# A change to a kernel

A Trainium2 kernel in raw Bass. Each change is traced through the code before it is run; then its result is given, and at the end why.

## The inputs

From the reference program:

~~~python
D_MODEL = 1024
BATCH = 1
SEQ = 256
DEPTH = 2
POOL_WINDOWS = (2, 4, 8, 16)
POOL_GROUP = 128
POOL_WIDTH = POOL_GROUP * len(POOL_WINDOWS)
ATTN_HEADS = 8
HEAD_DIM = 64
ATTN_WIDTH = ATTN_HEADS * HEAD_DIM
MOBA_BLOCK = 256
MOBA_TOPK = 3
Q_CHUNK = 64
RNN_BLOCKS = 10
RNN_BLOCK = 128
RNN_WIDTH = RNN_BLOCKS * RNN_BLOCK
RNN_CONV = 4
RG_C = 8.0
D_FF = 2816
FFN_CONV = 3
EPS = 1e-6
NEG_INF = -1e30
N_EVEN = (DEPTH + 1) // 2
N_ODD = DEPTH // 2
N_MIXERS = 2
N_SSD_LAYERS = (DEPTH + N_MIXERS - 1) // N_MIXERS
N_MLA_LAYERS = DEPTH // N_MIXERS
N_SUBLAYERS = 3
FFN_RES_WEIGHT = 0.5
NORM_EPS = 1e-6
SSD_EXPAND = 2
D_INNER = SSD_EXPAND * D_MODEL
SSD_HEAD_DIM = 64
SSD_HEADS = D_INNER // SSD_HEAD_DIM
SSD_GROUPS = 8
SSD_HEADS_PER_GROUP = SSD_HEADS // SSD_GROUPS
SSD_STATE = 128
SSD_CONV = 5
SSD_CHUNK = 128
SSD_CONV_CH = D_INNER + 2 * SSD_GROUPS * SSD_STATE
SSD_IN = D_INNER + SSD_CONV_CH + 2 * SSD_HEADS
SSD_NORM_GROUP = D_INNER // SSD_GROUPS
MLA_HEADS = 16
def setup_inputs(seed=0):
    out = dict(first_inputs(seed))
    for name, value in second_inputs(seed + 1).items():
        if name != "x":
            out[name + "_2"] = value
    return out
def setup_inputs(seed=0):
    import zlib
    import numpy as np
    out = dict(_drawn_inputs(seed))
    spreads = {}
    factors = {'pa_q_gain': 4.872,
     'pa_k_gain': 5.288,
     'rg_conv_b': 2.82,
     'rg_b_a': 8.0,
     'rg_b_x': 8.0,
     'ffn_conv_b': 4.939,
     'ssd_conv_b_2': 7.462,
     'ssd_d_2': 8.0,
     'ssd_norm_g_2': 3.054,
     'mla_q_norm_g_2': 8.0,
     'mla_kv_norm_g_2': 7.453,
     'mla_q_head_g_2': 8.0,
     'mla_k_head_g_2': 8.0}
    for name, (base, spread) in spreads.items():
        noise = np.random.default_rng([zlib.crc32(name.encode()), seed]).standard_normal(out[name].shape)
        drawn = base * np.exp(spread * noise) if base else spread * noise
        out[name] = jnp.asarray(drawn.astype(out[name].dtype))
    for name, factor in factors.items():
        out[name] = (out[name] * factor).astype(out[name].dtype)
    return out
~~~

## The kernel

This version passes the check below. Parts that the changes do not touch are left out, as marked.

~~~python
from contextlib import ExitStack
import numpy as np
import concourse.bass as bass
from concourse import mybir
F32 = mybir.dt.float32
F32R = mybir.dt.float32r
I32 = mybir.dt.int32
BF16 = mybir.dt.bfloat16
ALU = mybir.AluOpType
ACT = mybir.ActivationFunctionType
AX = mybir.AxisListType
P = 128
T = 256
D = 1024
KD = D // P
# ... lines 16 to 18 left out
RAW = 4
SPLIT = 2
HALF = SLAB // 2
RNN = 10
HEADS1, HD1 = 8, 64
SSD_H, SSD_G = 32, 8
# ... lines 25 to 30 stand in the diff
          ("g00_up", 22), ("g00_down", 11), ("ssd_in", 25), ("ssd_out", 8),
          ("g01_up", 22), ("g01_down", 11), ("g10_up", 22), ("g10_down", 11),
          ("mla_in", 3), ("mla_uq", 4), ("mla_ukv", 2), ("mla_out", 4),
# ... lines 34 to 38 left out
NSLABS = _n
SLABS = dict(STAGES)
UPS = ["pa_in", "f0_up", "rg_in", "f1_up", "g00_up", "ssd_in", "g01_up", "g10_up",
       "mla_in", "g11_up"]
EV0, OD0, _e, _o = {}, {}, 0, 0
for _name in UPS:
    EV0[_name], OD0[_name] = _e, _o
    _e += (SLABS[_name] + 1) // 2
    _o += SLABS[_name] // 2
# ... lines 48 to 84 left out
class Steps:
    def __init__(self, eng, sem):
        self.eng, self.sem, self.n, self.off = eng, sem, 0, None
    def put(self, ins):
        ins.then_inc(self.sem, 1)
        self.n += 1
        return self.n
    def wait(self, n):
        self.eng.wait_ge(self.sem, n if self.off is None else self.off + n)
    def link(self, ins):
        self.wait(self.put(ins))
    def enter(self, i, per):
        self.start, self.per, self.off = self.n, per, i * per
    def leave(self, times):
        assert self.n - self.start == self.per, (self.n - self.start, self.per)
        self.n, self.off = self.start + times * self.per, None
def plus(a, i, k):
    return a if i is None else i * k + a
def build(nc, x, slabs, par, con, tab, small, cvec, pos, wmod, out):
    with ExitStack() as ctx:
        def sb(name, shape, dt=F32):
            return ctx.enter_context(nc.sbuf_tensor(name, shape, dt))
        def sem(name):
            return ctx.enter_context(nc.semaphore(name))
        def over(name, shape, dt, at):
            return nc.alloc_sbuf_tensor_at(name, shape, dt, offset=at)
        raw = sb("raw", [P, RAW, SLAB])
        hi = sb("hi", [P, SPLIT, SLAB], F32R)
        lo = sb("lo", [P, SPLIT, SLAB], F32R)
        X = sb("X", [P, KD, T])
        XH = sb("XH", [P, KD, T], F32R)
        XL = sb("XL", [P, KD, T], F32R)
        hh_at = (nc.sbuf_base + 31) // 32 * 32
        HH = sb("HH", [P, KF, T], F32R)
        hl_at = (nc.sbuf_base + 31) // 32 * 32
        HL = sb("HL", [P, KF, T], F32R)
        A1 = sb("A1", [P, 16, T])
        A2 = sb("A2", [P, 16, T])
# ... lines 123 to 132 stand in the diff
        R = sb("R", [P, 2 * T])
        c4 = sb("c4", [P, 4 * RNN])
        tiny = sb("tiny", [P, 256])
        zero = sb("zero", [1, P], BF16)
        CS = sb("CS", [P, T])
        acr = sb("acr", [P, T], F32R)
        cols = sb("cols", [P, 4, 64])
        identr = sb("identr", [P, P], F32R)
        selr = sb("selr", [P, 64], F32R)
        maskr = sb("maskr", [P, 2 * P], F32R)
# ... lines 143 to 145 left out
        XS = over("XS", [P, 16, T], F32, hh_at)
# ... lines 147 to 158 left out
        UP = over("UP", [P, 3, 4, PAD + T], F32, hh_at)
        VRAW = over("VRAW", [P, 4, T], F32, hl_at)
        CAT1 = over("CAT1", [P, KD, T], F32, hl_at + 4 * T * 4)
        bank = [ctx.enter_context(nc.psum_tensor(f"bank{b}", [P, 512], F32)) for b in range(8)]
        names = """par_loaded late_loaded hi_ready lo_ready slab_used even_evacuated odd_evacuated
# ... lines 164 to 170 stand in the diff
            rg_arg rg_root silu_ready dt_z dt_u dt_log exponents_ready xs_turn xs_turned
            col_turn cols_ready cb_ready expo_ready decay_ready mt_ready y_ready yz_ready
            ysq_ready ysum_ready ysum_kept yroot_ready ydiag_ready yspread_ready yn_ready
            yh_ready decay_made lat_kept lat_sum lat_root lat_hi pe_scaled rope_summed
            mq_kept mq_sum mq_var mq_root mq_ready mk_kept mk_sum mk_var mk_root mk_diag
# ... lines 176 to 182 stand in the diff
            at = COL[name] + k
            return PAR[:, at:at + 1] if i is None else PAR[:, bass.ds(i * step + at, 1)]
        def col_span(name, w, k=0):
            return PAR[:, COL[name] + k:COL[name] + k + w]
# ... lines 187 to 192 left out
        def _(sp):
            sp.dma_start(X[:], x).then_inc(q["par_loaded"], 16)
            sp.dma_start(CN[:], con).then_inc(q["par_loaded"], 16)
            sp.dma_start(PAR[:], par).then_inc(q["par_loaded"], 16)
            def load(k, n, i=None):
                sp.wait_ge(q["lo_ready"], plus(2 * (n - RAW + 1), i, 2 * RAW))
                src = slabs[n] if i is None else slabs[i * RAW + n]
                sp.dma_start(raw[:, k, :], src).then_inc(raw_loaded[k], 16)
            for n in range(RAW):
                sp.dma_start(raw[:, n, :], slabs[n]).then_inc(raw_loaded[n], 16)
            loops = (NSLABS - RAW) // RAW
# ... lines 204 to 208 left out
            for k in range(4):
                sp.wait_ge(q["resid_ready"], RESID["g11_down"] + 2 * k + 2)
                sp.dma_start(out[:, 2 * k:2 * k + 2, :], X[:, 2 * k:2 * k + 2, :]).then_inc(q["out_stored"], 16)
            sp.wait_ge(q["out_stored"], 64)
        @block.tensor
        def _(pe):
# ... lines 215 to 221 left out
            def up_slab(stage, s, i=None):
                n = N0[stage] + s
                if s >= 4 or i is not None:
                    e, v = up_count(stage, s)
                    pe.wait_ge(e, plus(v - 2, i, 2))
                for m in range(2):
                    pe.wait_ge(q["lo_ready"], plus(2 * n + m + 1, i, 8))
# ... lines 229 to 241 left out
            def up_stage(stage, preps, between=None):
                loops = SLABS[stage] // 4 - 1 if SLABS[stage] >= 16 and between is None else 0
# ... lines 244 to 254 left out
            def down_slab(stage, s, i=None):
                n = N0[stage] + s
                pe.wait_ge(q["h_ready"], plus(HID[stage] + s + 1, i, 4))
                for kk in range(2):
                    pe.wait_ge(q["lo_ready"], plus(2 * n + kk + 1, i, 8))
# ... lines 260 to 268 left out
            def down_stage(stage, before=None):
                pe.wait_ge(q["h_ready"], HID[stage] + 1)
                for b in range(4, 8):
                    mm(bank[b][:, 0:2], zero[:, :], zero[:, 0:2], start=True, stop=False,
                       skip_group_check=True)
                loops = SLABS[stage] // 4 if SLABS[stage] > 8 else 0
                if loops:
                    with pe.Fori(0, loops) as i:
                        for s in range(4):
                            down_slab(stage, s, i)
                for s in range(4 * loops, SLABS[stage] - 1):
                    if before is not None:
                        before(s)
                    down_slab(stage, s)
                s = SLABS[stage] - 1
                n = N0[stage] + s
                pe.wait_ge(q["h_ready"], HID[stage] + s + 1)
                pe.wait_ge(q["lo_ready"], 2 * n + 2)
                for m in range(KD):
                    for kk in range(2):
                        last = three(bank[4 + m // 2][:, m % 2 * T:(m % 2 + 1) * T], n, kk * KD + m,
                                     HH[:, 2 * s + kk, :], HL[:, 2 * s + kk, :], start=False)
                    if m % 2 and m < KD - 1:
                        last.then_inc(q["pair_summed"], 1)
                last.then_inc(q["slab_used"], 1)
# ... lines 294 to 346 left out
            pe.wait_ge(q["zero_ready"], 1)
# ... lines 348 to 403 left out
            def ssd_between(s):
# ... lines 405 to 409 left out
                if s == 22:
                    pe.wait_ge(q["exponents_ready"], 1)
                    pe.wait_ge(q["xs_turned"], 8)
                    for v in range(4):
                        src = S[0:64, 2048 + (v // 2) * T + v % 2 * P:2048 + (v // 2) * T + v % 2 * P + P]
# ... lines 415 to 560 left out
            for r in range(4):
                j, half = r % 2, r // 2
# ... lines 563 to 580 left out
        def _(act):
            f = nc.scalar.activation
            def split_hi(n, i=None):
                if n >= NSLABS:
                    return
                act.wait_ge(raw_loaded[n % RAW], plus(16 * (n // RAW + 1), i, 16))
                if n >= SPLIT:
                    act.wait_ge(q["slab_used"], plus(n - SPLIT + 1, i, 4))
# ... lines 589 to 591 left out
            def down_stage(stage, between={}):
                loops = SLABS[stage] // 4 if SLABS[stage] > 8 and not between else 0
                if loops:
                    with act.Fori(0, loops) as i:
                        for s in range(4):
                            split_hi(N0[stage] + s + 2, i)
                for s in range(4 * loops, SLABS[stage] - 1):
                    split_hi(N0[stage] + s + 2)
                    if s in between:
                        between[s]()
            norms = [0]
            def norm(stage, layer=0, shift=None, bank_of_sums=3, then=None):
# ... lines 604 to 617 left out
                for kt in range(KD):
# ... lines 619 to 621 left out
                    else:
                        f(XH[:, kt, :], S[:, kt * T:(kt + 1) * T], ACT.Identity,
                          bias=MOD[:, 72 * layer + shift + kt:72 * layer + shift + kt + 1]).then_inc(q["xh_ready"], 1)
                if then is not None:
                    f(tiny[:, 61:62], tiny[:, 60:61], then)
            def conv_ffn(stage, layer):
                def pair(p, i=None):
                    b = p % 2
                    for side in range(2):
                        n = N0[stage] + 2 * p + side
                        split_hi(n + 2, i)
                        act.wait_ge(q["slab_used"], plus(n + 1, i, 4))
                        if side == 0 and p >= 2:
                            act.wait_ge(q["h_ready"], plus(HID[DOWN[stage]] + p - 1, i, 2))
                        for m in range(2):
                            k = 2 * p + m + 22 * side
                            last = f(S[:, b * 1024 + side * 512 + m * T:b * 1024 + side * 512 + (m + 1) * T],
                                     bank[n % 4][:, m * T:(m + 1) * T], ACT.Identity,
                                     scale=col(f"fconv{layer}", 88 + k, i, 4),
# ... lines 641 to 643 left out
                    act.wait_ge(e, plus(v, i, 2))
# ... lines 645 to 652 left out
            def gated_ffn(stage):
                def pair(p, i=None):
                    b = p % 2
                    n = N0[stage] + 2 * p
                    split_hi(n + 2, i)
                    act.wait_ge(q["slab_used"], plus(n + 1, i, 4))
                    if p >= 2:
                        act.wait_ge(q["h_ready"], plus(HID[DOWN[stage]] + p - 1, i, 2))
                    f(S[:, 2048 + b * 512:2560 + b * 512], bank[n % 4][:, :],
                      ACT.Silu).then_inc(evacuated[0], 1)
                    split_hi(n + 3, i)
                pair(0)
                pair(1)
                with act.Fori(0, 4) as i:
                    pair(2, i)
                    pair(3, i)
                pair(10)
            def attention(done, heads, scale, scores, cat, pairs):
                def exps(h):
# ... lines 672 to 674 left out
                    for j in range(2):
                        at = h % 2 * 512 + j * T
                        last = f(S[:, at:at + T], scores(h, j), ACT.Exp, scale=scale(h, j),
                                 bias=tiny[:, h % 2 * 8 + 2 + j:h % 2 * 8 + 3 + j],
                                 accum_out=tiny[:, h % 2 * 8 + 4 + j:h % 2 * 8 + 5 + j])
# ... lines 680 to 701 left out
            act.wait_ge(q["zero_ready"], 1)
# ... lines 703 to 705 left out
            f(cond[:, :], cond[:, :], ACT.Silu).then_inc(q["cond_ready"], 1)
# ... lines 707 to 732 left out
            for g in range(4):
                last = f(CAT1[:, g, :], bank[6 + g // 2][:, g % 2 * T:(g % 2 + 1) * T], ACT.Copy,
                         scale=col("pool_scale", g))
# ... lines 736 to 743 left out
            def softplus_1():
                f(tiny[:, 20:30], col_span("lam", 10), ACT.Abs).then_inc(q["act_steps"], 1)
                act.wait_ge(q["act_steps"], 2)
                f(tiny[:, 20:30], tiny[:, 20:30], ACT.Exp, scale=-1.0).then_inc(q["decay_z"], 1)
                f(tiny[:, 50:51], col("a_log"), ACT.Exp).then_inc(q["decay_z"], 1)
            def softplus_2():
# ... lines 750 to 753 left out
            def gate_tanhs(s):
# ... lines 755 to 757 left out
                f(S[:, 512 + s % 2 * T:512 + (s % 2 + 1) * T], bank[4 + s % 2][:, T:2 * T], ACT.Tanh,
                  scale=0.5, bias=c4[:, 3 * RNN + s:3 * RNN + s + 1]).then_inc(q["it_ready"], 1)
            act.wait_ge(q["c4_ready"], 1)
            for s in range(RNN):
# ... lines 762 to 767 left out
                f(S[:, s % 2 * T:(s % 2 + 1) * T], bank[n % 4][:, T:2 * T], ACT.Identity,
                  scale=col("rconv", 30 + s), bias=col("rconvb", s)).then_inc(q["lin_ready"], 1)
# ... lines 770 to 773 left out
            for s in range(RNN):
                at = 1024 + s * T
                f(S[:, at:at + T], A1[:, s, :], ACT.Tanh, scale=c4[:, s:s + 1],
                  bias=c4[:, s:s + 1]).then_inc(q["act_steps"], 1)
                act.wait_ge(q["act_steps"], 2 + RNN + s + 1)
                f(A1[:, s, :], A1[:, s, :], ACT.Exp, scale=c4[:, RNN + s:RNN + s + 1],
# ... lines 780 to 784 left out
            down_stage("rg_out")
            norm("f1_up", then=ACT.Gelu_apprx_tanh)
            conv_ffn("f1_up", 1)
            down_stage("f1_down")
            act.wait_ge(q["mod_ready"], 1)
            norm("g00_up", 0, 0, then=ACT.Silu)
            gated_ffn("g00_up")
            def rope_table():
# ... lines 793 to 798 stand in the diff
                act.wait_ge(e, v)
                dst = (A2 if s < 8 else XS)[:, 2 * (s % 8):2 * (s % 8) + 2, :]
                f(dst, S[:, s % 2 * 512:(s % 2 + 1) * 512].rearrange("p (a t) -> p a t", a=2),
                  ACT.Silu).then_inc(q["silu_ready"], 1)
            for s in range(25):
# ... lines 804 to 806 left out
                if s < 16:
                    if s >= 2:
                        act.wait_ge(q["silu_ready"], s - 1)
                    for m in range(2):
                        last = f(S[:, s % 2 * 512 + m * T:s % 2 * 512 + (m + 1) * T],
                                 bank[n % 4][:, m * T:(m + 1) * T], ACT.Identity,
                                 scale=col("sconv", 64 + 2 * s + m), bias=col("sconvb", 2 * s + m))
# ... lines 814 to 823 left out
                if s == 17:
# ... lines 825 to 827 left out
                    f(S[0:64, 2304:2560], S[0:64, 2304:2560], ACT.Exp, scale=-1.0).then_inc(q["dt_z"], 1)
# ... lines 829 to 836 left out
            for h in range(SSD_H):
# ... lines 838 to 847 left out
                f(E[:, 1, :], E[:, 1, :], ACT.Copy, scale=cols[:, 0, h:h + 1])
                f(E[:, 2, :], E[:, 2, :], ACT.Copy, scale=cols[:, 1, 32 + h:33 + h]).then_inc(q["decay_ready"], 1)
# ... lines 850 to 854 left out
            f(tiny[:, 80:96], tiny[:, 64:80], ACT.Sqrt, scale=1.0 / 256, bias=tiny[:, 59:60]).then_inc(q["yroot_ready"], 1)
            for g in range(SSD_G):
# ... lines 857 to 869 stand in the diff
                split_hi(n + 2)
                act.wait_ge(q["slab_used"], n + 1)
                two = bank[n % 4][:, :].rearrange("p (a t) -> p a t", a=2)
                for t in (2 * s, 2 * s + 1):
                    g = col("mqn", t) if t < 3 else col("mkn", t - 3) if t < 5 else col("mkh")
                    last = f(A1[:, t, :], two[:, t % 2, :], ACT.Copy, scale=g)
# ... lines 876 to 886 left out
            f(tiny[:, 116:118], bank[4][:, 0:2], ACT.Sqrt, scale=1.0 / 384, bias=tiny[:, 59:60])
            f(tiny[:, 118:120], bank[4][:, 2:4], ACT.Sqrt, scale=1.0 / 256, bias=tiny[:, 59:60])
            f(R[64:P, 0:T], bank[5][64:P, 0:T], ACT.Sqrt, scale=1.0 / 256,
              bias=tiny[64:P, 59:60]).then_inc(q["lat_root"], 1)
            for u in range(8):
# ... lines 892 to 900 left out
                src = bank[u // 2 % 2 * 2 + u % 2]
                f(S[:, u % 2 * 512:u % 2 * 512 + 512], src[:, :], ACT.Square)
                f(S[:, 1024 + u % 2 * 512:1536 + u % 2 * 512], src[:, :], ACT.Copy,
                  scale=col("mqh")).then_inc(q["mq_kept"], 1)
# ... lines 905 to 907 left out
            for u in range(8):
# ... lines 909 to 914 left out
                src = bank[u % 4]
                f(S[0:64, u % 4 * 512:u % 4 * 512 + 512], src[0:64, :], ACT.Square)
                f(KH[0:64, 2 * u:2 * u + 2, :], src[0:64, :].rearrange("p (a t) -> p a t", a=2), ACT.Copy,
                  scale=PAR[0:64, COL["mkh"]:COL["mkh"] + 1])
                f(A1[64:P, 2 * u:2 * u + 2, :], src[64:P, :].rearrange("p (a t) -> p a t", a=2),
# ... lines 920 to 928 left out
                      lambda p: A1[:, p, :], HEADS1 // 2)
            act.wait_ge(q["head_kept"], 12)
# ... lines 931 to 936 stand in the diff
        @block.vector
        def _(dve):
            v = nc.vector
            step = Steps(dve, q["vec_steps"])
            stt = v.scalar_tensor_tensor
            def two(ap, a=2):
                return ap.rearrange("p (a t) -> p a t", a=a)
            def split_lo(n, i=None, halves=(0, 1)):
                if n >= NSLABS:
                    return
                for h in halves:
                    dve.wait_ge(q["hi_ready"], plus(2 * n + h + 1, i, 8))
# ... lines 949 to 956 stand in the diff
                            split_lo(N0[stage] + s + 2, i)
                for s in range(4 * loops, SLABS[stage] - 2):
# ... lines 959 to 964 stand in the diff
                    last = v.tensor_tensor(S[:, 0:2 * T], S[:, 0:2 * T], S[:, 2 * pair * T:2 * (pair + 1) * T],
                                           ALU.add)
# ... lines 967 to 969 left out
            def residual(stage, gate=None, more=True):
                following = N0[stage] + SLABS[stage]
                if stage in HID:
                    split_lo(following, halves=(0,))
                for k in range(4):
                    if k == 3 and more:
                        fold_squares(norms[0])
                    if stage in HID:
# ... lines 978 to 980 left out
                        else:
                            dve.wait_ge(q["slab_used"], N0[stage] + SLABS[stage])
# ... lines 983 to 988 left out
                    if gate is None and k < 3:
                        v.tensor_tensor(X[:, 2 * k:2 * k + 2, :], two(bank[b][:, :]), X[:, 2 * k:2 * k + 2, :],
                                        ALU.add).then_inc(q["resid_ready"], 2)
                    elif gate is None:
                        for m in (6, 7):
                            v.tensor_tensor(X[:, m, :], bank[b][:, m % 2 * T:(m % 2 + 1) * T], X[:, m, :],
                                            ALU.add).then_inc(q["resid_ready"], 1)
                    else:
                        for m in (2 * k, 2 * k + 1):
                            stt(out=X[:, m, :], in0=bank[b][:, m % 2 * T:(m % 2 + 1) * T],
                                scalar=GT[:, gate + m:gate + m + 1], in1=X[:, m, :],
                                op0=ALU.mult, op1=ALU.add).then_inc(q["resid_ready"], 1)
                split_lo(following, halves=(1,))
            norms = [0]
            def norm(stage, gain=None, shift=None):
# ... lines 1004 to 1011 left out
                def rest(kt):
                    dve.wait_ge(q["xh_ready"], 8 * k + kt + 1)
                    high = XH[:, kt, :].bitcast(F32)
                    if shift is None:
                        last = v.tensor_tensor(XL[:, kt, :], S[:, kt * T:(kt + 1) * T], high, ALU.subtract)
                    else:
                        last = stt(out=XL[:, kt, :], in0=S[:, kt * T:(kt + 1) * T],
                                   scalar=MOD[:, shift + kt:shift + kt + 1], in1=high,
                                   op0=ALU.add, op1=ALU.subtract)
                    last.then_inc(q["x_ready"], 1)
                for kt in range(KD):
                    g = col(gain, kt) if shift is None else MG[:, gain + kt:gain + kt + 1]
                    stt(out=S[:, kt * T:(kt + 1) * T], in0=X[:, kt, :], scalar=g, in1=bank[4][:, 0:T],
                        op0=ALU.mult, op1=ALU.mult).then_inc(q["scaled_ready"], 1)
                    if kt >= 2:
                        rest(kt - 2)
# ... lines 1028 to 1047 stand in the diff
                          (HH[:, bass.ds(i * 4 + at, 2), :], HL[:, bass.ds(i * 4 + at, 2), :]))
                step.link(made)
                step.link(v.tensor_copy(hh, two(buf)))
                v.tensor_tensor(hl, two(buf), hh.bitcast(F32), ALU.subtract).then_inc(q["h_ready"], 1)
            def conv_ffn(stage, layer, gelus):
                def pair(p, i=None):
                    b = p % 2
                    for side in range(2):
                        n = N0[stage] + 2 * p + side
                        split_lo(n + 2, i)
                        dve.wait_ge(q["lin_ready"], plus(LIN[stage] + 2 * p + side + 1, i, 4))
                        marks = []
                        for tap in (1, 2):
                            for m in range(2):
# ... lines 1062 to 1066 left out
                                last = stt(out=z, in0=bank[n % 4][:, m * T:(m + 1) * T - tap],
                                           scalar=col(f"fconv{layer}", (2 - tap) * 44 + k, i, 4), in1=z,
                                           op0=ALU.mult, op1=ALU.add)
# ... lines 1070 to 1072 left out
                    dve.wait_ge(q["gelu_ready"], plus(gelus + p + 1, i, 2))
                    e, val = up_count(stage, 2 * p)
                    dve.wait_ge(e, plus(val, i, 2))
# ... lines 1076 to 1080 left out
                with dve.Fori(0, 4) as i:
                    step.enter(i, 12)
                    pair(2, i)
# ... lines 1084 to 1090 stand in the diff
                    split_lo(n + 2, i)
                    split_lo(n + 3, i)
                    e, val = up_count(stage, 2 * p)
                    dve.wait_ge(e, plus(val, i, 2))
                    dve.wait_ge(q["slab_used"], plus(n + 2, i, 4))
                    buf = S[:, 3072 + b * 512:3584 + b * 512]
                    made = v.tensor_tensor(buf, S[:, 2048 + b * 512:2560 + b * 512], bank[(n + 1) % 4][:, :],
                                           ALU.mult)
                    step.link(made)
                    at = 2 * p
                    hh, hl = ((HH[:, at:at + 2, :], HL[:, at:at + 2, :]) if i is None else
                              (HH[:, bass.ds(i * 4 + at, 2), :], HL[:, bass.ds(i * 4 + at, 2), :]))
                    v.tensor_copy(hh, two(buf)).then_inc(evacuated[1], 1)
# ... lines 1104 to 1109 stand in the diff
                    step.enter(i, 2)
                    gated_pair(2, i)
                    gated_pair(3, i)
                    step.leave(4)
                gated_pair(10)
            def attention(done, heads, scale=None, slopes=None):
                def maxima(h):
                    dve.wait_ge(q["scores_ready"], done + h + 1)
                    if slopes is None:
                        s = two(bank[h % 2][:, :])
                    else:
# ... lines 1121 to 1123 left out
                        step.link(stt(out=buf, in0=DIST, scalar=slopes[h] / scale, in1=bank[h % 2][:, :],
                                      op0=ALU.mult, op1=ALU.add))
# ... lines 1126 to 1131 left out
                    else:
                        v.tensor_scalar(t[:, 2:4], t[:, 0:2], -scale, None, ALU.mult).then_inc(q["shift_ready"], 1)
# ... lines 1134 to 1162 left out
            v.memset(zero[:, :], 0.0).then_inc(q["zero_ready"], 1)
# ... lines 1164 to 1176 left out
            for s in range(8):
                split_lo(s + 2)
                if 3 <= s <= 6:
                    dve.wait_ge(q["qk_sum"], s - 2)
                    at = 2048 + (s - 3) * 512
                    step.link(v.tensor_scalar(S[:, at:at + 512], bank[1 + s][:, :], 1.0 / HD1, EPS,
                                              ALU.mult, ALU.add))
# ... lines 1184 to 1192 left out
            def softplus_1():
                dve.wait_ge(q["decay_z"], 2)
                v.tensor_scalar(u, z, 1.0, None, ALU.add).then_inc(q["decay_u"], 1)
            def softplus_2():
                dve.wait_ge(q["decay_l"], 1)
                step.link(v.tensor_scalar(c4[:, 30:40], col_span("lam", 10), -1.0, None, ALU.mult))
                step.link(log1p_rest(z, u, lg, c4[:, 0:10], c4[:, 30:40], c4[:, 20:30]))
                v.tensor_scalar(c4[:, 10:20], c4[:, 20:30], -4.0, None, ALU.mult)
# ... lines 1201 to 1207 stand in the diff
                t = S[:, 512 + s % 2 * T:512 + (s % 2 + 1) * T]
                dve.wait_ge(q["it_ready"], s + 1)
                step.link(v.tensor_scalar(t, t, 0.5, 0.5, ALU.mult, ALU.add))
                v.tensor_tensor(IX[:, s, :], t, S[:, s % 2 * T:(s % 2 + 1) * T], ALU.mult).then_inc(q["ix_ready"], 1)
            for s in range(RNN):
# ... lines 1213 to 1215 left out
                for tap in (1, 2, 3):
                    zt = S[:, s % 2 * T + tap:(s % 2 + 1) * T]
                    last = stt(out=zt, in0=bank[n % 4][:, T:2 * T - tap], scalar=col("rconv", (3 - tap) * 10 + s),
                               in1=zt, op0=ALU.mult, op1=ALU.add)
# ... lines 1220 to 1225 left out
            for s in range(RNN):
# ... lines 1227 to 1229 left out
                stt(out=th, in0=sq, scalar=1.0, in1=th, op0=ALU.add, op1=ALU.mult).then_inc(q["rg_arg"], 1)
            dve.wait_ge(q["ix_ready"], RNN)
            for s in range(RNN):
# ... lines 1233 to 1235 left out
                step.link(v.tensor_tensor_scan(IX[:, s, :], a, th, 0.0, ALU.mult, ALU.add))
# ... lines 1237 to 1240 left out
                    last.then_inc(q["h_ready"], 1)
            down_stage("rg_out")
# ... lines 1243 to 1253 stand in the diff
                step.link(v.tensor_scalar(R[:, 0:T], CS[:, :], con_mat("phase", 1), 1.0 / TWO_PI, ALU.add, ALU.mult))
                step.link(v.tensor_scalar(R[:, 0:T], R[:, 0:T], ROUND, None, ALU.add))
                step.link(v.tensor_scalar(R[:, 0:T], R[:, 0:T], -ROUND, None, ALU.add))
            def angles_2():
                for part in TURN:
                    step.link(stt(out=CS[:, :], in0=R[:, 0:T], scalar=-part, in1=CS[:, :], op0=ALU.mult, op1=ALU.add))
                step.link(v.tensor_scalar(CS[:, :], CS[:, :], con_mat("phase", 1), None, ALU.add))
                v.tensor_scalar(CS[:, :], CS[:, :], 3.1415925, -3.1415925, ALU.min, ALU.max).then_inc(q["angle_ready"], 1)
            def rope_table():
# ... lines 1263 to 1269 stand in the diff
                n = N0["ssd_in"] + s
                split_lo(n + 2)
                if s < 16:
                    dve.wait_ge(q["lin_ready"], LIN["ssd_in"] + s + 1)
                    marks = [0, 0]
                    for k, d in ((0, 2), (1, 1), (3, -1), (4, -2)):
                        for m in range(2):
                            base = s % 2 * 512 + m * T
                            src = bank[n % 4][:, m * T:(m + 1) * T]
                            if d > 0:
                                zt, src = S[:, base + d:base + T], src[:, 0:T - d]
                            else:
                                zt, src = S[:, base:base + T + d], src[:, -d:T]
                            if k:
                                step.wait(marks[m])
                            last = stt(out=zt, in0=src, scalar=col("sconv", 32 * k + 2 * s + m), in1=zt,
                                       op0=ALU.mult, op1=ALU.add)
# ... lines 1287 to 1294 left out
                if s == 17:
                    dve.wait_ge(q["dt_z"], 1)
                    v.tensor_scalar(S[0:64, 2560:2816], S[0:64, 2304:2560], 1.0, None,
                                    ALU.add).then_inc(q["dt_u"], 1)
# ... lines 1299 to 1360 left out
            for g in range(SSD_G):
# ... lines 1362 to 1364 left out
                for k in (2 * g, 2 * g + 1):
                    last = stt(out=A1[:, k, :], in0=A1[:, k, :], scalar=col("snorm", k), in1=bank[g % 4][:, 0:T],
# ... lines 1367 to 1369 left out
                    group_rest(g - 1)
            group_rest(SSD_G - 1)
# ... lines 1372 to 1384 stand in the diff
                split_lo(N0["mla_in"] + s + 2)
            for k in range(5):
# ... lines 1387 to 1394 left out
            step.link(stt(out=tiny[:, 124:128], in0=tiny[:, 120:124], scalar=1.0 / 96, in1=tiny[:, 120:124],
# ... lines 1396 to 1426 left out
            for s in range(2):
# ... lines 1428 to 1432 left out
                v.tensor_tensor(heads_of(raw_k, 8), heads_of(raw_k, 8), per_head(112, 8),
                                ALU.add).then_inc(q["mk_var"], 1)
# ... lines 1435 to 1446 left out
            for r in range(4):
                j, half = r % 2, r // 2
                dve.wait_ge(q["mv_turn"], r + 1)
                v.tensor_scalar(VT2[:, j, half * 512:(half + 1) * 512], bank[r][:, :], tiny[:, 122 + j:123 + j],
# ... lines 1451 to 1455 left out
            gated_ffn("g11_up")
            down_stage("g11_down")
            residual("g11_down", 40, more=False)
        @block.gpsimd
        def _(pool):
            g = nc.gpsimd
            step = Steps(pool, q["pool_steps"])
            step.link(g.memset(UP[:, :, :, 0:PAD], 0.0))
            pool.dma_start(cond[:, :], cvec).then_inc(q["cond_loaded"], 16)
            pool.dma_start(posi[:, :], pos).then_inc(q["late_loaded"], 16)
# ... lines 1466 to 1472 stand in the diff
            src = UP[:, 0]
            for lvl in range(4):
                w = 1 << lvl
                dst = UP[:, 1 + lvl % 2]
                prev = src if lvl == 0 else UP[:, 1 + (lvl - 1) % 2]
                if lvl == 0:
                    step.link(g.tensor_tensor(dst[:, :, PAD:], prev[:, :, PAD:], prev[:, :, PAD - w:PAD - w + T], ALU.add))
                else:
                    step.link(g.tensor_tensor(dst[:, lvl:, PAD:], prev[:, lvl:, PAD:],
                                              prev[:, lvl:, PAD - w:PAD - w + T], ALU.add))
            pool.wait_ge(q["late_loaded"], 16 * 4)
            for gi in range(4):
                own = UP[:, 1 + gi % 2, gi, PAD:]
# ... lines 1486 to 1520 stand in the diff
    m = w.shape[1] // P
    t = w.reshape(KD, P, m, P).transpose(2, 1, 0, 3).reshape(m // 2, 2, P, KD * P)
    return t.transpose(0, 2, 1, 3).reshape(m // 2, P, SLAB)
def _down_slabs(w):
    k = w.shape[0] // P
    return w.reshape(k // 2, 2, P, D).transpose(0, 2, 1, 3).reshape(k // 2, P, SLAB)
# ... lines 1527 to 1626 left out
~~~

## The check

Each version is built for the chip and then run in the instruction-level simulator with its race detector on. The run must end, and the outputs must be finite and agree with the reference within bounds. A version can fail by a data race, a semaphore race, a deadlock, NaN or inf, wrong values, a read of memory that it has not written, or a refusal by the build. The simulator fills memory that was never written with NaN and refuses most reads of bytes that still belong to an earlier tile.

## Change 1, to the kernel above

~~~diff
--- before.py
+++ after.py
@@ -25,6 +25,8 @@
 MLA_H = 16
 EPS = 1e-6
 DMA_SCRATCH = 8192
+MODW = 3
+MODS = 144
 MASKED = -(2.0 ** 100)
 STAGES = [("pa_in", 8), ("pa_out", 4), ("f0_up", 22), ("f0_down", 11),
           ("rg_in", 10), ("rg_out", 5), ("f1_up", 22), ("f1_down", 11),
@@ -123,10 +125,9 @@
         S = sb("S", [P, 4096])
         PAR = sb("PAR", [P, NPAR])
         CN = sb("CN", [P, NCON])
-        modw = sb("modw", [P, 2, D])
+        modw = sb("modw", [P, MODW, D])
         cond = sb("cond", [P, D])
         posi = sb("posi", [P, T], I32)
-        modp = sb("modp", [P, 72, 16])
         MOD = sb("MOD", [P, 2 * 72])
         MG = sb("MG", [P, 2 * 24])
         GT = sb("GT", [P, 2 * 24])
@@ -164,7 +165,7 @@
             x_ready h_ready pair_summed resid_ready squares_ready squares_folded sum_ready
             norm_ready diag_ready spread_ready scaled_ready xh_ready lin_ready gelu_ready
             first_queries vec_steps act_steps pool_steps identr_ready cond_ready cond_loaded
-            mod_summed mod_taken mod_ready zero_ready angle_ready table_ready decay_z
+            mod_used mod_ready zero_ready angle_ready table_ready decay_z
             decay_u decay_l c4_ready qk_squares qk_sum qk_var qk_norm v_turned vt_ready
             pooled pool_mixed cat_hi scores_ready shift_ready exp_ready prob_ready
             turn_ready turned_ready head_ready head_kept ri_ready it_ready ix_ready rg_exp
@@ -176,7 +177,7 @@
             mk_spread mk_ready mv_turn mv_turned out_stored""".split()
         q = {name: sem(name) for name in names}
         raw_loaded = [sem(f"raw_loaded{k}") for k in range(RAW)]
-        mod_loaded = [sem(f"mod_loaded{k}") for k in range(2)]
+        mod_loaded = [sem(f"mod_loaded{k}") for k in range(MODW)]
         evacuated = (q["even_evacuated"], q["odd_evacuated"])
         block = ctx.enter_context(nc.Block())
         def col(name, k=0, i=None, step=0):
@@ -793,6 +794,7 @@
                 act.wait_ge(q["angle_ready"], 1)
                 f(CS[:, :], CS[:, :], ACT.Sin).then_inc(q["table_ready"], 1)
             down_stage("g00_down", {4: rope_table})
+            act.wait_ge(q["mod_ready"], 2)
             norm("ssd_in", 0, 24, then=ACT.Silu)
             def ssd_silu(s):
                 e, v = up_count("ssd_in", s)
@@ -857,13 +859,15 @@
                 act.wait_ge(q["yn_ready"], g + 1)
                 f(HH[:, 2 * g:2 * g + 2, :], A1[:, 2 * g:2 * g + 2, :], ACT.Copy).then_inc(q["yh_ready"], 1)
             down_stage("ssd_out")
+            act.wait_ge(q["mod_ready"], 3)
             norm("g01_up", 0, 48, then=ACT.Silu)
             gated_ffn("g01_up")
             down_stage("g01_down")
-            act.wait_ge(q["mod_ready"], 2)
+            act.wait_ge(q["mod_ready"], 4)
             norm("g10_up", 1, 0, then=ACT.Silu)
             gated_ffn("g10_up")
             down_stage("g10_down")
+            act.wait_ge(q["mod_ready"], 5)
             norm("mla_in", 1, 24)
             for s in range(3):
                 n = N0["mla_in"] + s
@@ -931,6 +935,7 @@
             cat_hi(A1)
             for s in range(3):
                 split_hi(N0["mla_out"] + s + 2)
+            act.wait_ge(q["mod_ready"], 6)
             norm("g11_up", 1, 48, 6, ACT.Silu)
             gated_ffn("g11_up")
             down_stage("g11_down")
@@ -949,8 +954,8 @@
                     at = slice(h * HALF, (h + 1) * HALF)
                     v.tensor_tensor(lo[:, n % SPLIT, at], raw[:, n % RAW, at],
                                     hi[:, n % SPLIT, at].bitcast(F32), ALU.subtract).then_inc(q["lo_ready"], 1)
-            def down_stage(stage, between={}):
-                loops = SLABS[stage] // 4 if SLABS[stage] > 8 and not between else 0
+            def down_stage(stage, between={}, mods=0):
+                loops = SLABS[stage] // 4 if SLABS[stage] > 8 and not between and not mods else 0
                 if loops:
                     with dve.Fori(0, loops) as i:
                         for s in range(4):
@@ -959,6 +964,7 @@
                     split_lo(N0[stage] + s + 2)
                     if s in between:
                         between[s]()
+                    modulation(mods)
             def fold_squares(k):
                 for pair in (1, 2):
                     dve.wait_ge(q["squares_ready"], 8 * k + 2 * pair + 2)
@@ -1028,20 +1034,26 @@
                 rest(KD - 2)
                 rest(KD - 1)
                 split_lo(N0[stage] + 1)
-            def modulation(layer):
-                dve.wait_ge(q["mod_summed"], 72 * (layer + 1))
-                M = MOD[:, 72 * layer:72 * layer + 72]
-                step.link(v.tensor_reduce(M, modp[:, :, :], AX.X, ALU.add))
-                v.tensor_tensor(M, M, col_span("bmod", 72, 72 * layer), ALU.add).then_inc(q["mod_taken"], 1)
-                dve.wait_ge(q["mod_taken"], layer + 1)
-                for sub in range(3):
-                    at = 24 * layer + 8 * sub
-                    stt(out=MG[:, at:at + 8], in0=M[:, 24 * sub + 8:24 * sub + 16], scalar=1.0,
-                        in1=col_span("ng", 8, at), op0=ALU.add, op1=ALU.mult)
-                    last = v.tensor_scalar(GT[:, at:at + 8], M[:, 24 * sub + 16:24 * sub + 24],
-                                           1.0 if sub == 1 else 0.5, None, ALU.mult)
-                last.then_inc(q["mod_ready"], 1)
-                dve.wait_ge(q["mod_ready"], layer + 1)
+            units = [0]
+            def modulation(count):
+                for n in range(units[0], min(units[0] + count, MODS)):
+                    w = modw[:, n % MODW, :]
+                    dve.wait_ge(mod_loaded[n % MODW], 16 * (n // MODW + 1))
+                    if n == 0:
+                        dve.wait_ge(q["cond_ready"], 1)
+                    v.tensor_tensor_reduce(out=w, in0=w, in1=cond[:, :], scale=1.0, scalar=0.0, op0=ALU.mult,
+                                           op1=ALU.add, accum_out=MOD[:, n:n + 1]).then_inc(q["mod_used"], 1)
+                    if n % 24 == 23:
+                        modulation_ready(n // 24)
+                units[0] = min(units[0] + count, MODS)
+            def modulation_ready(g):
+                M, at = MOD[:, 24 * g:24 * g + 24], 8 * g
+                dve.wait_ge(q["mod_used"], 24 * g + 24)
+                step.link(v.tensor_tensor(M, M, col_span("bmod", 24, 24 * g), ALU.add))
+                stt(out=MG[:, at:at + 8], in0=M[:, 8:16], scalar=1.0, in1=col_span("ng", 8, at),
+                    op0=ALU.add, op1=ALU.mult)
+                v.tensor_scalar(GT[:, at:at + 8], M[:, 16:24], 1.0 if g % 3 == 1 else 0.5, None,
+                                ALU.mult).then_inc(q["mod_ready"], 1)
             def hidden(buf, stage, p, i=None, made=None):
                 at = 2 * p
                 hh, hl = ((HH[:, at:at + 2, :], HL[:, at:at + 2, :]) if i is None else
@@ -1084,7 +1096,7 @@
                     pair(3, i)
                     step.leave(4)
                 pair(10)
-            def gated_ffn(stage):
+            def gated_ffn(stage, mods=0):
                 def gated_pair(p, i=None):
                     b = p % 2
                     n = N0[stage] + 2 * p
@@ -1104,6 +1116,11 @@
                     e, val = up_count(stage, 2 * p + 1)
                     dve.wait_ge(e, plus(val, i, 2))
                     v.tensor_tensor(hl, two(buf), hh.bitcast(F32), ALU.subtract).then_inc(q["h_ready"], 1)
+                if mods:
+                    for p in range(11):
+                        gated_pair(p)
+                        modulation(mods)
+                    return
                 gated_pair(0)
                 gated_pair(1)
                 with dve.Fori(0, 4) as i:
@@ -1201,7 +1218,7 @@
                 step.link(v.tensor_scalar(c4[:, 0:10], c4[:, 20:30], 4.0, None, ALU.mult))
                 v.tensor_scalar(c4[:, 20:30], col_span("rba", 10), 0.5, None, ALU.mult)
                 v.tensor_scalar(c4[:, 30:40], col_span("rbx", 10), 0.5, None, ALU.mult).then_inc(q["c4_ready"], 1)
-            down_stage("f0_down", {3: softplus_1, 4: softplus_2})
+            down_stage("f0_down", {3: softplus_1, 4: softplus_2}, mods=2)
             residual("f0_down")
             norm("rg_in", "nmix1")
             def gated_input(s):
@@ -1243,11 +1260,10 @@
             residual("rg_out")
             norm("f1_up", "nffn1")
             conv_ffn("f1_up", 1, 11)
-            modulation(0)
-            down_stage("f1_down")
+            down_stage("f1_down", mods=2)
             residual("f1_down")
             norm("g00_up", 0, 0)
-            gated_ffn("g00_up")
+            gated_ffn("g00_up", mods=2)
             def angles_1():
                 step.link(v.tensor_copy(CS[:, :], posi[:, :]))
                 step.link(v.tensor_scalar(CS[:, :], CS[:, :], col("inv_freq"), None, ALU.mult))
@@ -1263,7 +1279,7 @@
                 dve.wait_ge(q["table_ready"], 1)
                 step.link(v.tensor_scalar(CS[:, :], CS[:, :], con_mat("sign", 1), con_mat("nope", 1),
                                           ALU.mult, ALU.add))
-            down_stage("g00_down", {1: angles_1, 3: angles_2, 5: rope_table})
+            down_stage("g00_down", {1: angles_1, 3: angles_2, 5: rope_table}, mods=2)
             residual("g00_down", 0)
             norm("ssd_in", 8, 24)
             for s in range(25):
@@ -1372,13 +1388,12 @@
             down_stage("ssd_out")
             residual("ssd_out", 8)
             norm("g01_up", 16, 48)
-            gated_ffn("g01_up")
-            modulation(1)
-            down_stage("g01_down")
+            gated_ffn("g01_up", mods=2)
+            down_stage("g01_down", mods=2)
             residual("g01_down", 16)
             norm("g10_up", 24, 72)
-            gated_ffn("g10_up")
-            down_stage("g10_down")
+            gated_ffn("g10_up", mods=2)
+            down_stage("g10_down", mods=2)
             residual("g10_down", 24)
             norm("mla_in", 32, 96)
             for s in range(3):
@@ -1466,7 +1481,7 @@
             pool.dma_start(A2[:, 0:12, :].rearrange("p a t -> p (a t)"), small).then_inc(q["late_loaded"], 16)
             pool.dma_start(A2[:, 12:16, :].rearrange("p a t -> p (a t)"), tab[:, 0:4 * T]).then_inc(q["late_loaded"], 16)
             pool.dma_start(DIST, tab[:, 4 * T:6 * T]).then_inc(q["late_loaded"], 16)
-            for k in range(2):
+            for k in range(MODW):
                 pool.dma_start(modw[:, k, :], wmod[k]).then_inc(mod_loaded[k], 16)
             for e in evacuated:
                 pool.wait_ge(e, 1)
@@ -1486,35 +1501,10 @@
                 step.link(g.tensor_tensor(own, own, INV[:, gi, :], ALU.mult))
                 last = g.tensor_tensor(UP[:, 0, gi, PAD:], own, UP[:, 0, gi, PAD:], ALU.subtract)
             last.then_inc(q["pooled"], 1)
-            pool.wait_ge(q["cond_ready"], 1)
-            def unit(k, n, i, layer, load):
-                w = modw[:, k, :]
-                pool.wait_ge(mod_loaded[k], plus(16 * (n // 2 + 1), i, 16))
-                step.link(g.tensor_tensor(w, w, cond[:, :], ALU.mult))
-                half = D // 2
-                while half > 16:
-                    step.link(g.tensor_tensor(w[:, 0:half], w[:, 0:half], w[:, half:2 * half], ALU.add))
-                    half //= 2
-                local = n - 72 * layer
-                dst = (modp[:, local, :] if i is None else
-                       modp[:, bass.ds(i * 2 + local, 1), :].rearrange("p a s -> p (a s)"))
-                g.tensor_tensor(dst, w[:, 0:16], w[:, 16:32], ALU.add).then_inc(q["mod_summed"], 1)
-                if load:
-                    pool.wait_ge(q["mod_summed"], plus(n + 1, i, 2))
-                    src = wmod[n + 2] if i is None else wmod[i * 2 + (n + 2)]
-                    pool.dma_start(modw[:, k, :], src).then_inc(mod_loaded[k], 16)
-            for layer in range(2):
-                if layer:
-                    pool.wait_ge(q["mod_taken"], 1)
-                n0 = 72 * layer
-                with pool.Fori(0, 35 + (layer == 0)) as i:
-                    step.enter(i, 12)
-                    unit(0, n0, i, layer, True)
-                    unit(1, n0 + 1, i, layer, True)
-                    step.leave(35 + (layer == 0))
-                if layer:
-                    unit(0, n0 + 70, None, layer, False)
-                    unit(1, n0 + 71, None, layer, False)
+            with pool.Fori(0, MODS // MODW - 1) as i:
+                for k in range(MODW):
+                    pool.wait_ge(q["mod_used"], plus(k + 1, i, MODW))
+                    pool.dma_start(modw[:, k, :], wmod[i * MODW + (MODW + k)]).then_inc(mod_loaded[k], 16)
 def _feature_cols(a):
     return np.ascontiguousarray(a).reshape(-1, P).T
 def _up_slabs(w):
~~~

### Trace

1. Hunks in order.
- Constants MODW = 3, MODS = 144.
- `modw` becomes [P, 3, D]; `modp` goes.
- `mod_summed` and `mod_taken` go, `mod_used` comes, and `mod_loaded` has three entries.
- ACT waits on `mod_ready` 2, 3, 4, 5, 6 are added or renumbered; the wait on 1 stays.
- DVE `down_stage` takes `mods`, drops its Fori when mods is nonzero, and calls `modulation(mods)`.
- `modulation` is rewritten with `tensor_tensor_reduce` into MOD; `modulation_ready` writes MOD, MG and GT.
- `gated_ffn` gets an unrolled form.
- Call sites pass mods=2; `modulation(0)` and `modulation(1)` go.
- Pool loads three slots, loses the arithmetic, and keeps a load loop.

2. Space and semaphores. `modw` grows by 4096 bytes per partition and `modp` gives back 72*16*4 = 4608, so use falls by 512. `hh_at` and `hl_at` are taken before these allocations. Semaphores: two names out, one in, one more `mod_loaded`; net zero.

3. Do the units reach 144? `down_stage` iterates `range(4 * loops, SLABS[stage] - 2)`, which is 9 trips for 11 slabs, so 18 units. `gated_ffn` gives 11*2 = 22. Running totals: f0_down 18, f1_down 36, g00_up 58, g00_down 76, g01_up 98, g01_down 116, g10_up 138, g10_down min(156, 144) = 144. Group g is complete at 24g+24 units.
- norm g00_up needs 24 and has 36.
- ssd_in needs 48 and has 76.
- g01_up needs 72 and has 76.
- g10_up needs 96 and has 116.
- mla_in needs 120 and has 144.
- g11_up needs 144 and has 144.
Every group is emitted before its first reader, the tightest one with four units to spare at g01_up.

4. Slot recycling. First units: n=0 waits `mod_loaded[0]` >= 16 and, on completion, raises `mod_used` to 1. Pool at i=0, k=0 waits for `k+1` = 1 and loads wmod[3] into slot 0. n=3 waits `16 * (3 // 3 + 1)` = 32. Middle, i=20, k=1: the wait is 62, which is unit 61 (61 % 3 = 1); the load is wmod[64], and unit 64 waits 16*22 = 352, the 22nd load of slot 1. Last, i=46, k=2: the wait is 141, unit 140 in slot 2, and the load is wmod[143], which unit 143 awaits at 768. The Fori has 144//3 - 1 = 47 trips.

5. Can two DMAs share one slot's semaphore in flight? The next load of slot k follows `mod_used`, whose unit already waited for the full count of the previous load. The Trainium skill (DMA page) says only the full multiple of 16 means landed; here only one load per slot is ever in flight. No semaphore race appears.

6. Is `cond` ready on DVE? Pool used to wait `cond_ready`; the wait moves to DVE at n == 0, before the first read of `cond`. ACT's in-place Silu carries that increment, early in its program. Later units follow on the same queue.

7. Does DVE wait on something that waits on DVE? Unit 0 sits in f0_down. Pool's initial loads precede its `evacuated` waits, and its refill loop follows the pooling of the first stage, which DVE has left behind. Afterwards Pool waits only for `mod_used`, so no cycle forms. The ACT waits 1 to 6 stand after stages in which step 3 places the matching increments. No deadlock.

8. Accumulator columns. `modulation_ready` waits `mod_used` >= 24g + 24 on DVE itself; only DVE increments it, so all 24 columns have completed. `step.link` then orders the bias add before MG and GT read M. The skill's VectorE page warns that a same-engine read-after-write without a wait is stale; both such pairs inside this block are closed.

9. The old `dve.wait_ge(q["mod_ready"], layer + 1)` is gone. Does DVE read MG or GT unordered? MG is written first; GT follows on the strict FIFO DVE and carries `mod_ready`. ACT waits `mod_ready` g+1 before each norm that uses group g. DVE's `in0=X, scalar=g, in1=bank[4]` needs the spread sum that follows ACT's squares and root of that same norm, and `fold_squares` waits on `squares_ready`, which ACT raises in the norm. Hence DVE's MG read is behind ACT's wait for `mod_ready`. The GT read comes in a later residual of the same group: g00_down reads 0:8, ssd_out 8:16, g01_down 16:24, g10_down 24:32, mla_out 32:40, g11_down 40:48. ACT's bias read of MOD is covered directly, and DVE's MOD read in `rest` follows `xh_ready`. The exact norm lines are partly left out, but the visible PE/ACT/DVE chain closes this.

10. Does a unit write near a concurrent reader? While ACT reads group g columns in a norm, DVE may write only later columns; n never returns to an older one. MG and GT writes at 8g are disjoint from earlier slices too.

11. Values. Old layout: MG at 24*layer + 8*sub from M[24*sub+8 ...]; new: at = 8g from M[8:16] of group g = 3*layer + sub, the same columns. The gate factor `g % 3 == 1` equals sub == 1. The bmod offset 24g matches. The reduction multiplies by cond and sums all 1024 products, as the halving tree did, in fp32.

12. Unrolled `gated_pair(p)`. With i None, p = 4 gives n = N0+8, `at` = 8; the old form gave i=1, p=2: 4+4 = 8 and counts plus 2. These agree. `step.off` is None outside Fori, so `link` waits on the absolute count. ACT and PE may keep their loops, since the increments per pair are unchanged. The unrolled f1_down and its split_lo counts behave likewise.

13. Operand legality. `tensor_tensor_reduce` runs on VectorE with SBUF fp32 operands, all starting at partition 0, so the quadrant hang does not apply; out equals in0 exactly, without partial overlap. The Trainium skill does not say anything about this builder's signature.

14. Weighing. No count, index or order breaks. The riskiest new access is DVE's read of MG, which is behind `act.wait_ge(q["mod_ready"], ...)` before each ACT norm that uses a group. The remaining doubt is the new instruction and the unprinted norm lines. The forecast is a pass.

Verdict before the run: it passes the check (chance of passing: 84 in 100).

### Result

The version passed the check. It also gave the right result on a Trainium2 chip.

## Why change 1 passed

A near version deadlocked:

~~~text
DeadlockException: Deadlock detected!
simulate(): machine quiescent with 42 timeline(s) still parked — deadlock:
  core 0 I-12796: parked on SemWait { wait: SyncWait { sync_type: semaphore, id: 129, ant_name: Some("mod_ready"), wait_mode: sem_ge_imm, wait_value: Some(3), wait_reg: None }, receive_overhead_ns: 8 }
  core 0 I-16368: parked on SemWait { wait: SyncWait { sync_type: semaphore, id: 111, ant_name: Some("squares_ready"), wait_mode: sem_ge_imm, wait_value: Some(52), wait_reg: None }, receive_overhead_ns: 7 }
[cut]
~~~

From that version to this one:

~~~diff
--- before.py
+++ after.py
@@ -1280,5 +1280,5 @@
                 step.link(v.tensor_scalar(CS[:, :], CS[:, :], con_mat("sign", 1), con_mat("nope", 1),
                                           ALU.mult, ALU.add))
-            down_stage("g00_down", {1: angles_1, 3: angles_2, 5: rope_table}, mods=1)
+            down_stage("g00_down", {1: angles_1, 3: angles_2, 5: rope_table}, mods=2)
             residual("g00_down", 0)
             norm("ssd_in", 8, 24)
~~~

The easiest place to break is the pacing of the units. `modulation_ready` raises `mod_ready` only when `n % 24 == 23`, so `act.wait_ge(q["mod_ready"], 3)` before `norm("g01_up", 0, 48, then=ACT.Silu)` needs 72 units issued on DVE before that norm.

By the code, a down stage of 11 slabs runs `range(4 * loops, SLABS[stage] - 2)`, 9 trips with loops 0. An unrolled `gated_ffn` runs 11 pairs. With mods=2 the running totals are 18, 36, 58 and, after g00_down, 76. `down_stage("ssd_out")` adds none, so 76 must cover 72, a margin of four. The other groups have more room.

The near version differs only in mods=1 on g00_down: 58 + 9 = 67, five short. ACT parks on `mod_ready` at 3, as the message prints. DVE parks on `squares_ready` at 52, which is 8*6 + 2*1 + 2: `fold_squares` with k=6, pair 1. Counting norms from pa_in as 0, k=6 is the g01_up norm, whose squares are folded inside `residual("ssd_out", 8)`. ACT raises those squares only after its wait. The five missing units sit behind that fold, in `gated_ffn("g01_up", mods=2)`, so neither engine can move. The message names the semaphores and values; tying each to its engine is read from the code.

The trace in hindsight. Step 3 decided it: 76 units against the 72 that g01_up needs, the margin the near version loses. Recounting its totals (18, 36, 58, 76, 98, 116, 138, 144) gives the same numbers.

Step 7 leaned on step 3 for the absence of a cycle, and named no DVE wait on ACT's squares; step 9 did name it. Steps 7 and 9 also rest partly on left-out norm and PE lines. The pass settles, for the simulator, step 13's doubt whether the build takes `tensor_tensor_reduce` and step 14's about the unprinted norm lines. The reported right result on the chip is separate evidence for the passing version; the near version on a chip is not run.

To carry over. When background work is spread over a schedule in fixed portions, add the portions up to each consumer's wait, counting real loop trips and stages that contribute none. Check that the producer does not itself wait for that consumer before issuing the rest.
